# A change to a kernel

A Trainium2 kernel in Tile. Each change is traced through the code before it is run; then its result is given, and at the end why.

## The inputs

From the reference program:

~~~python
D_MODEL = 1024
BATCH = 1
SEQ = 1024
DEPTH = 1
DEC_BATCH = 8
DEC_SEQ = 4
PAST_LEN = 8192
PAGE_SIZE = 128
D_MIX = D_MODEL
D_CONV = D_MIX // 2
CONV_HEADS = 8
D_POOL = D_MIX - D_CONV
POOL_WINDOWS = (2, 4, 8, 16)
N_POOL_GROUPS = len(POOL_WINDOWS)
POOL_GC = D_POOL // N_POOL_GROUPS
POOL_MAX = max(POOL_WINDOWS)
CONV_W = 3
D_IN = 4 * D_CONV + 2 * D_POOL
EPS = 1e-6
kernel_name = "hymba_conv_pool_decoder_step"
_drawn_inputs = setup_inputs
def setup_inputs(seed: int = 0) -> dict:
    key = jax.random.key(seed)
    ks = jax.random.split(key, 12)
    f32 = jnp.float32
    x_prompt = jax.random.normal(ks[0], (BATCH, SEQ, D_MODEL), f32)
    x_sample = jax.random.normal(ks[1], (DEC_BATCH, DEC_SEQ, D_MODEL), f32)
    state_conv = jax.random.normal(ks[2], (DEPTH, DEC_BATCH, CONV_W - 1, D_CONV), f32)
    state_pool = jax.random.normal(ks[3], (DEPTH, DEC_BATCH, POOL_MAX - 1, D_POOL), f32)
    norm_g = 1.0 + 0.02 * jax.random.normal(ks[4], (DEPTH, D_MODEL), f32)
    w_in = jax.random.normal(ks[5], (DEPTH, D_MODEL, D_IN), f32) * D_MODEL ** -0.5
    conv_w = jax.random.normal(ks[6], (DEPTH, CONV_W, D_CONV), f32) * CONV_W ** -0.5
    pool_w = jax.random.normal(ks[7], (DEPTH, N_POOL_GROUPS, POOL_GC, POOL_GC), f32) * POOL_GC ** -0.5
    pool_scale = 1.0 + 0.02 * jax.random.normal(ks[8], (DEPTH, D_POOL), f32)
    w_out = jax.random.normal(ks[9], (DEPTH, D_MIX, D_MODEL), f32) * D_MIX ** -0.5
    final_g = 1.0 + 0.02 * jax.random.normal(ks[10], (D_MODEL,), f32)
    return {"x_prompt": x_prompt, "x_sample": x_sample,
            "state_conv": state_conv, "state_pool": state_pool,
            "norm_g": norm_g, "w_in": w_in, "conv_w": conv_w, "pool_w": pool_w,
            "pool_scale": pool_scale, "w_out": w_out, "final_g": final_g}
def setup_inputs(seed=0):
    import zlib
    import numpy as np
    out = dict(_drawn_inputs(seed))
    spreads = {}
    factors = {}
    for name, (base, spread) in spreads.items():
        noise = np.random.default_rng([zlib.crc32(name.encode()), seed]).standard_normal(out[name].shape)
        drawn = base * np.exp(spread * noise) if base else spread * noise
        out[name] = __import__('jax').numpy.asarray(drawn.astype(out[name].dtype))
    for name, factor in factors.items():
        out[name] = (out[name] * factor).astype(out[name].dtype)
    return out
~~~

## The kernel

This version passes the check below.

~~~python
from contextlib import ExitStack
import concourse.bass as bass
import concourse.tile as tile
from concourse import mybir
from concourse._compat import with_exitstack
F32 = mybir.dt.float32
F32R = mybir.dt.float32r
AF = mybir.ActivationFunctionType
ALU = mybir.AluOpType
ET = mybir.EngineType
P = 128
D = 1024
KD = D // P
KH = KD // 2
SEQ = 1024
NB, NS = 8, 4
NSAMP = NB * NS
TOK = SEQ + NSAMP
NT = 3
TN = TOK // NT
NG = 4
NJ = 4
TAPS = 3
PM = 16
NWARM = 10
EPS = 1e-6
PAIRS = [(("v", 0), ("zb", 0)), (("c", 0), ("u", 0)), (("za", 0), ("b", 0)),
         (("v", 3), ("zb", 3)), (("c", 1), ("u", 1)), (("za", 1), ("b", 1)),
         (("v", 2), ("zb", 2)), (("c", 2), ("u", 2)), (("za", 2), ("b", 2)),
         (("v", 1), ("zb", 1)), (("c", 3), ("u", 3)), (("za", 3), ("b", 3))]
NP = len(PAIRS)
M_ORDER = [t for pair in PAIRS for t in pair]
NF = 2
M_BASE = {"b": 0, "c": 512, "u": 1024, "za": 1536, "v": 2048, "zb": 2560}
E_ORDER = [0, 4, 7, 1, 6, 2, 5, 3]
WF = NF * P + 1
NTT = 5
T0 = NTT * P
TC = TOK - T0
NTOK = (TOK + P - 1) // P
C_CW = 0
C_PS = C_CW + TAPS * NJ
C_CNT = C_PS + NG
C_FG = C_CNT + PM
C_ALL = C_FG + KD
@with_exitstack
def trunk(ctx, tc, xt, xres, xct, w_first, w_in, w_out, pool_w, par, fg, sconv, spool,
          yt, yc_out, nconv_p, npool_p, nconv_s, npool_s):
    nc = tc.nc
    cst = ctx.enter_context(tc.tile_pool(name="cst", bufs=1))
    xp = ctx.enter_context(tc.tile_pool(name="xp", bufs=1))
    wp = ctx.enter_context(tc.tile_pool(name="wp", bufs=1))
    tp = ctx.enter_context(tc.tile_pool(name="tp", bufs=9))
    sp = ctx.enter_context(tc.tile_pool(name="sp", bufs=3))
    sm = ctx.enter_context(tc.tile_pool(name="sm", bufs=2))
    ps = ctx.enter_context(tc.tile_pool(name="ps", bufs=8, space=bass.MemoryType.PSUM))
    cols = [slice(n * TN, (n + 1) * TN) for n in range(NT)]
    both = slice(0, 2 * TN)
    MUL, ADD = ALU.mult, ALU.add
    vt = nc.vector.tensor_tensor
    def tmp(name, dtype=F32):
        return tp.tile([P, TOK], dtype, tag="tmp", name=name)
    def snap(name):
        return sp.tile([P, TN], F32, tag="snap", name=name)
    def bank(name):
        return ps.tile([P, 512], F32, tag="ps", name=name)
    def xtile(tag, name):
        return xp.tile([P, 2, KH, TN], F32R, tag=tag, name=name)
    wz = nc.const_aps.tensor(1.0, [P, 512], mybir.dt.bfloat16)
    pw = bank("warm")
    for _ in range(NWARM):
        nc.tensor.matmul(pw, wz[:, 0:P], wz, start=True, stop=True)
    raw = {2: xp.tile([P, KD, TN], F32, tag="xa", name="raw_2"),
           1: xp.tile([P, KD, TN], F32, tag="xc", name="raw_1"),
           0: xp.tile([P, KD, TN], F32, tag="xd", name="raw_0")}
    wfraw = wp.tile([P, KD, WF], F32, tag="wraw", name="wfraw")
    def load_x(n, k, m):
        nc.sync.dma_start(raw[n][:, k:k + m, :], xt[:, n * KD + k:n * KD + k + m, :])
    for k, m in ((0, 1), (1, 1), (2, 1), (3, 1), (4, 2), (6, 2)):
        nc.sync.dma_start(wfraw[:, k:k + m, :], w_first[:, k:k + m, :])
        load_x(2, k, m)
    for n in (0, 1):
        for k in (0, 4):
            load_x(n, k, 4)
    wraw = {}
    def load_w(p):
        t = wp.tile([P, 4, KH * P], F32, tag="wraw", name=f"wraw_{p}")
        nc.sync.dma_start(t, w_in[:, 2 * p - 2:2 * p].rearrange("p t (h k) c -> p (t h) (k c)", h=2))
        wraw[p] = t
    eps = cst.tile([P, 1], F32, name="eps")
    nc.vector.memset(eps, EPS)
    warm = cst.tile([P, 1], F32, name="warm")
    nc.scalar.activation(warm[:, 0:1], eps, AF.Sqrt)
    ones = tmp("ones")[:, :P]
    nc.vector.memset(ones, 1.0)
    one = cst.tile([P, 1], F32, name="one")
    nc.vector.memset(one, 1.0)
    onesr = cst.tile([P, P], F32R, name="onesr")
    nc.vector.tensor_copy(onesr, ones)
    ident = sm.tile([P, 19 * NB], F32, tag="swin", name="ident")[:, :P]
    nc.gpsimd.memset(ident, 0.0)
    nc.gpsimd.affine_select(out=ident, in_=ident, compare_op=ALU.not_equal, fill=1.0, base=0,
                            pattern=[[-1, P]], channel_multiplier=1)
    ss = cst.tile([P, NTOK], F32, name="ss")
    nc.vector.memset(ss, 1.0)
    part = cst.tile([P, C_ALL], F32, name="part")
    scb = cst.tile([P, NJ, 6 * NB], F32, name="scb")
    spb = cst.tile([P, NG, 19 * NB], F32, name="spb")
    vb = cst.tile([P, PM + TOK], F32, name="vb")
    nc.vector.memset(vb[:, 0:PM], 0.0)
    up = cst.tile([P, 2 + TOK], F32, name="up")
    nc.vector.memset(up[:, 0:2], 0.0)
    ncp = cst.tile([P, NJ, 2], F32, name="ncp")
    npp = cst.tile([P, NG, PM - 1], F32, name="npp")
    R = cst.tile([P, TOK], F32, name="R")
    R2 = cst.tile([P, TOK], F32, name="R2")
    gain = cst.tile([P, KD], F32, name="gain")
    def split2(hi, lo, src):
        nc.scalar.activation(hi, src, AF.Copy)
        nc.vector.tensor_tensor(lo, src, hi.bitcast(F32), op=ALU.subtract)
    def split(dst, src):
        split2(dst[:, 0], dst[:, 1], src)
    A11, A12, A22 = xtile("xe", "A11"), xtile("xf", "A12"), xtile("xg", "A22")
    A21 = xtile("xb", "A21")
    pl = [xtile("xh", "pl_0"), xtile("xi", "pl_1")]
    blocks = {(0, 0): A11, (0, 1): A12, (1, 0): A21, (1, 1): A22, (2, 0): pl[0], (2, 1): pl[1]}
    def split_x(n, k, m):
        dst = blocks[n, k // KH]
        ks = slice(k % KH, k % KH + m)
        split2(dst[:, 0, ks], dst[:, 1, ks], raw[n][:, k:k + m])
    w0 = [wp.tile([P, 2, KH, 2 * P], F32R, tag="wt", bufs=5, name=f"w0_{h}") for h in range(2)]
    def prep_w0(k):
        t, q = w0[k // KH], k % KH
        src, g = wfraw[:, k, :2 * P], wfraw[:, k, 2 * P:]
        nc.scalar.activation(t[:, 0, q], src, AF.Copy, scale=g)
        nc.vector.scalar_tensor_tensor(t[:, 1, q], src, g, t[:, 0, q].bitcast(F32),
                                       op0=ALU.mult, op1=ALU.subtract)
    pm = {}
    def project_first(n, k):
        if k == 0:
            for i in range(2):
                pm[i, n] = bank(f"pm_{i}_{n}")[:, :TN]
        for s, (a, b) in enumerate(((0, 0), (1, 0), (0, 1))):
            for i in range(2):
                nc.tensor.matmul(pm[i, n], w0[k // KH][:, a, k % KH, i * P:(i + 1) * P],
                                 blocks[n, k // KH][:, b, k % KH],
                                 start=k == 0 and s == 0, stop=k == KD - 1 and s == 2)
    unit = {}
    tw = {}
    def gain_w(p):
        for k in range(KD):
            t = wraw[p][:, 0::2] if k < KH else wraw[p][:, 1::2]
            t = t[:, :, k % KH * P:(k % KH + 1) * P]
            nc.scalar.activation(t, t, AF.Copy, scale=gain[:, k:k + 1])
    def make_t(p):
        w = wraw[p]
        t = wp.tile([P, 4, KH * P], F32, tag="tw", name=f"tw_{p}")
        nc.vector.tensor_tensor(t[:, 0:2], w[:, 2:4], w[:, 0::2], op=ALU.subtract)
        nc.vector.tensor_tensor(t[:, 2], w[:, 3], t[:, 0], op=ALU.subtract)
        nc.vector.tensor_tensor(t[:, 3], w[:, 1], t[:, 2], op=ALU.subtract)
        tw[p] = t
    def make_unit(p, u):
        t = wp.tile([P, 2, 2, KH * P], F32R, tag="wt", bufs=5, name=f"w{u}_{p}")
        src = {"a": wraw, "b": wraw, "c": tw, "d": tw}[u][p][:, 0:2 if u in "ac" else 4][:, -2:]
        split(t, src)
        unit[p, u] = t
    WHERE = {"B21": ("a", 1), "B11": ("a", 0), "B12": ("b", 0), "B22": ("b", 1),
             "T1": ("c", 0), "T3": ("c", 1), "T2": ("d", 0), "T4": ("d", 1)}
    def block(pt, p, w, x, first, last):
        u, i = WHERE[w]
        t = unit[p, u]
        seq = [(k, a, b) for k in range(KH) for a, b in ((0, 1), (1, 0))]
        seq += [(k, 0, 0) for k in range(KH)]
        for s, (k, a, b) in enumerate(seq):
            nc.tensor.matmul(pt, t[:, a, i, k * P:(k + 1) * P], x[:, b, k],
                             start=first and s == 0, stop=last and s == len(seq) - 1,
                             skip_group_check=True)
    def load_rows(t, xk):
        nc.sync.dma_start(xk, xres[t * P:(t + 1) * P])
        return xk
    def square_rows(t, xk):
        nc.scalar.activation(xk, xk, AF.Square, accum_out=ss[:, t:t + 1])
    REST = 2 * TN - T0
    def squares_head(acc):
        sh = tmp("sq_h")[:, :KD * REST].rearrange("p (k c) -> p k c", k=KD)
        nc.scalar.activation(sh, raw[1][:, :, TN - REST:], AF.Square)
        return sh
    def sums_head(acc, sh):
        vt(sh[:, :4], sh[:, :4], sh[:, 4:], op=ADD)
        vt(sh[:, :2], sh[:, :2], sh[:, 2:4], op=ADD)
        vt(acc[:, :REST], sh[:, 0], sh[:, 1], op=ADD)
    def squares_last():
        sq = []
        for k in range(0, KD, 3):
            t = tmp(f"sq_{k}").rearrange("p (k c) -> p k c", c=TN)[:, :min(3, KD - k)]
            nc.scalar.activation(t, raw[2][:, k:min(k + 3, KD)], AF.Square)
            sq.append(t)
        return sq
    def sums_last(acc, sq):
        out = acc[:, REST:TC]
        vt(sq[0], sq[0], sq[1], op=ADD)
        vt(sq[0][:, :2], sq[0][:, :2], sq[2], op=ADD)
        yield
        vt(out, sq[0][:, 0], sq[0][:, 1], op=ADD)
        vt(out, out, sq[0][:, 2], op=ADD)
    def sums_rest(acc):
        pt = bank("rest")
        for t in range(NTT, NTOK):
            m = min(P, TOK - t * P)
            i = t - NTT
            nc.tensor.matmul(pt[:m, i:i + 1], acc[:, i * P:i * P + m], one, start=True, stop=True)
        nc.scalar.copy(ss[:, NTT:NTOK - 1], pt[:, :NTOK - 1 - NTT])
        nc.scalar.copy(ss[:NSAMP, NTOK - 1:], pt[:NSAMP, NTOK - 1 - NTT:NTOK - NTT])
    def rows():
        mru = sm.tile([P, 3, NTOK], F32, tag="mru", bufs=1, name="mru")
        ms, r, u = mru[:, 0], mru[:, 1], mru[:, 2]
        nc.vector.tensor_scalar(ms, ss, 1.0 / D, EPS, op0=ALU.mult, op1=ALU.add)
        nc.scalar.activation(u, ms, AF.Sqrt)
        nc.vector.reciprocal(r, u)
        nc.vector.tensor_tensor(u, ms, r, op=ALU.mult)
        nc.vector.tensor_tensor(u, u, r, op=ALU.mult)
        nc.vector.tensor_scalar(u, u, -0.5, 1.5, op0=ALU.mult, op1=ALU.add)
        nc.vector.tensor_tensor(r, r, u, op=ALU.mult)
        rh = sm.tile([P, NTOK], F32R, tag="rh", bufs=1, name="rh")
        nc.scalar.activation(rh, r, AF.Copy)
        vt(u, r, rh.bitcast(F32), op=ALU.subtract)
        dh, dl = (tp.tile([P, TOK], F32R, tag="tmp", name=f"diag_{a}") for a in range(2))
        for t in range(NTOK):
            m = min(P, TOK - t * P)
            nc.scalar.activation(dh[:, t * P:t * P + m], ident[:, :m], AF.Copy, scale=rh[:, t:t + 1].bitcast(F32))
            nc.vector.tensor_scalar(dl[:, t * P:t * P + m], ident[:, :m], u[:, t:t + 1], None, op0=ALU.mult)
        return dh, dl
    def rows_out(diag):
        for n in range(NT):
            pt = bank(f"pr_{n}")[:, :TN]
            for a in (1, 0):
                nc.tensor.matmul(pt, onesr, diag[a][:, cols[n]], start=a == 1, stop=a == 0)
            nc.scalar.copy(R[:, cols[n]], pt)
        nc.scalar.activation(R2, R, AF.Square)
    def sums_row(sums, name):
        w = sums.shape[1]
        pt = bank(f"pr_{name}")[:, :w]
        two = [tp.tile([P, TOK], F32R, tag="tmp", name=f"two_{a}_{name}")[:, :w] for a in range(2)]
        split2(two[0], two[1], sums)
        for a in (1, 0):
            nc.tensor.matmul(pt, onesr, two[a], start=a == 1, stop=a == 0)
        return pt
    def rows_rsqrt(out, pt, name):
        t = tp.tile([P, 512], F32, tag="tmp", name=f"rt_{name}")[:, :pt.shape[1]]
        nc.scalar.activation(t, pt, AF.Sqrt, scale=1.0 / D, bias=eps[:, 0:1])
        nc.vector.reciprocal(out, t)
        nc.vector.scalar_tensor_tensor(t, pt, D * EPS, out, op0=ALU.add, op1=ALU.mult)
        nc.vector.tensor_tensor(t, t, out, op=ALU.mult)
        nc.vector.tensor_scalar(t, t, -0.5 / D, 1.5, op0=ALU.mult, op1=ALU.add)
        nc.vector.tensor_tensor(out, out, t, op=ALU.mult)
    def silu(z):
        nc.scalar.activation(z, z, AF.Silu)
    done = []
    spill = []
    def finish_mix(m, name):
        done.append(m)
        if len(done) < KD:
            d = tc.dram_tile([P, TOK], F32, name=f"spill_{name}")
            nc.sync.dma_start(d, m)
            spill.append(d)
    pooled = {}
    szb = {}
    pws = cst.tile([P, 2, NG, P], F32R, name="pws")
    def after_v(g):
        w = 2 << g
        nc.scalar.copy(spb[:, g, 15 * NB:], vb[:, PM + SEQ:])
        nc.scalar.copy(npp[:, g, :], vb[:, PM + SEQ - 15:PM + SEQ])
        a, sa = vb, spb[:, g, :]
        bufs = [tmp(f"win_{g}_{z}") for z in range(min(g + 1, 2))]
        sbufs = [sm.tile([P, 19 * NB], F32, tag="swin", name=f"swin_{g}_{z}") for z in range(min(g + 1, 2))]
        st = 0
        for l in range(g + 1):
            s = 1 << l
            lo2 = 2 * s
            o, so = bufs[l % 2], sbufs[l % 2]
            nc.vector.tensor_tensor(o[:, lo2:PM + SEQ], a[:, lo2:PM + SEQ], a[:, lo2 - s:PM + SEQ - s], op=ALU.add)
            st += s
            nc.vector.tensor_tensor(so[:, st * NB:], sa[:, st * NB:], sa[:, (st - s) * NB:(19 - s) * NB], op=ALU.add)
            a, sa = o, so
        pt = tmp(f"pl_{g}")
        nc.vector.scalar_tensor_tensor(pt[:, 0:SEQ], a[:, PM:PM + SEQ], 1.0 / w, vb[:, PM:PM + SEQ],
                                       op0=ALU.mult, op1=ALU.subtract)
        nc.vector.scalar_tensor_tensor(pt[:, SEQ:], sa[:, 15 * NB:], 1.0 / w, spb[:, g, 15 * NB:],
                                       op0=ALU.mult, op1=ALU.subtract)
        e = w - 1
        ft = sm.tile([P, PM], F32, tag="first", bufs=1, name=f"first_{g}")
        nc.vector.tensor_tensor(ft[:, :e], a[:, PM:PM + e], part[:, C_CNT:C_CNT + e], op=ALU.mult)
        nc.vector.tensor_tensor(pt[:, 0:e], ft[:, :e], vb[:, PM:PM + e], op=ALU.subtract)
        two = [tmp(f"pooled_{g}_{a}", F32R) for a in range(2)]
        split2(two[0], two[1], pt)
        pooled[g] = two
    def pool_linear(g):
        m = tmp(f"yb_{g}")
        for n in range(NT):
            pt = bank(f"pp_{g}_{n}")
            for s, (a, b) in enumerate(((0, 1), (1, 0), (0, 0))):
                nc.tensor.matmul(pt[:, :TN], pws[:, a, g, :], pooled[g][b][:, cols[n]],
                                 start=(s == 0), stop=(s == 2))
            nc.vector.scalar_tensor_tensor(m[:, cols[n]], pt[:, :TN], part[:, C_PS + g:C_PS + g + 1],
                                           szb[g][:, cols[n]], op0=ALU.mult, op1=ALU.mult)
        finish_mix(m, f"b_{g}")
    keep = {}
    def after_u(j):
        nc.scalar.copy(scb[:, j, 2 * NB:], up[:, 2 + SEQ:])
        nc.scalar.copy(ncp[:, j, :], up[:, SEQ:SEQ + 2])
        yc = tmp(f"yc_{j}")
        cw = [part[:, C_CW + 4 * t + j:C_CW + 4 * t + j + 1] for t in range(TAPS)]
        nc.scalar.activation(yc[:, :SEQ], up[:, 0:SEQ], AF.Copy, scale=cw[0])
        nc.scalar.activation(yc[:, SEQ:], scb[:, j, 0:NSAMP], AF.Copy, scale=cw[0])
        for t in (1, 2):
            nc.vector.scalar_tensor_tensor(yc[:, :SEQ], up[:, t:t + SEQ], cw[t], yc[:, :SEQ],
                                           op0=ALU.mult, op1=ALU.add)
            nc.vector.scalar_tensor_tensor(yc[:, SEQ:], scb[:, j, t * NB:t * NB + NSAMP], cw[t],
                                           yc[:, SEQ:], op0=ALU.mult, op1=ALU.add)
        vt(yc, yc, R, op=MUL)
        keep["yc"] = yc
    def strassen(p, S1, S2, S3, S4, hooks):
        (q, j), (_, _) = PAIRS[p]
        if q == "v":
            left = vb[:, PM:]
            right = szb[j] = tmp(f"szb_{j}")
            scale = R
        elif q == "c":
            left, right = tmp(f"t_{j}"), tmp(f"um_{j}")
            scale = R2
        else:
            left, right = tmp(f"z_{j}"), tmp(f"y_{j}")
            scale = R
        n0, n1, n2 = cols
        def plain(i, name):
            pt = bank(name)[:, :TN]
            block(pt, p, ("B11", "B12")[i], pl[0], True, False)
            block(pt, p, ("B21", "B22")[i], pl[1], False, True)
            return pt
        a = bank(f"a_{p}")[:, :TN]
        s1 = snap(f"s1_{p}")
        block(a, p, "B11", A11, True, False)
        nc.scalar.copy(s1, a)
        b = bank(f"b_{p}")[:, :TN]
        block(b, p, "T2", S2, True, False)
        t1 = snap(f"t1_{p}")
        vt(t1, b, s1, op=ADD)
        c = bank(f"c_{p}")[:, :TN]
        block(c, p, "T1", S1, True, False)
        hooks.get("rest", lambda: None)()
        pL = plain(0, f"l_{p}")
        hooks.get("rows", lambda: None)()
        vt(left[:, n2], pL, scale[:, n2], op=MUL)
        block(a, p, "B21", A12, False, True)
        vt(left[:, n0], a, scale[:, n0], op=MUL)
        block(b, p, "T3", S3, False, False)
        t2 = snap(f"t2_{p}")
        vt(t2, b, s1, op=ADD)
        vt(right[:, n1], c, t2, op=ADD)
        hooks["early"]()
        pR = plain(1, f"r_{p}")
        if q == "v":
            vt(right[:, n2], pR, R[:, n2], op=MUL)
        elif q == "c":
            vt(up[:, 2 + 2 * TN:], pR, left[:, n2], op=MUL)
        else:
            nc.scalar.copy(right[:, n2], pR)
        hooks["middle"]()
        block(b, p, "T4", A22, False, True)
        vt(left[:, n1], b, s1, op=ADD)
        vt(left[:, n1], left[:, n1], scale[:, n1], op=MUL)
        block(c, p, "B22", S4, False, True)
        vt(right[:, n0], c, t1, op=ADD)
        hooks["late"]()
        if q == "v":
            after_v(j)
            vt(right[:, both], right[:, both], R[:, both], op=MUL)
            silu(right)
        elif q == "c":
            vt(up[:, 2:2 + 2 * TN], right[:, both], left[:, both], op=MUL)
            after_u(j)
        else:
            silu(left)
            vt(left, left, keep["yc"], op=MUL)
            vt(right, right, left, op=MUL)
            finish_mix(right, f"a_{j}")
    szb[0] = tmp("szb_0")
    heads = [vb[:, PM:], szb[0]]
    n0, n1, n2 = cols
    with tc.manual_schedule(engines={ET.PE, ET.Activation, ET.DVE, ET.Pool}):
        for k in range(KD):
            prep_w0(k)
            split_x(2, k, 1)
            project_first(2, k)
        nc.vector.tensor_copy(gain.rearrange("p (k o) -> p k o", o=1), wfraw[:, :, 2 * P:])
        load_w(1)
        nc.sync.dma_start(part, par)
        xk = [load_rows(t, q[:, :D]) for t, q in enumerate((R, R2, up[:, 2:]))]
        acc = tmp("acc")
        for n in (0, 1):
            for k in range(0, KD, 2):
                split_x(n, k, 2)
            for k in range(KD):
                project_first(n, k)
        sh = squares_head(acc)
        S1f, S3f, S2f = raw[1][:, KH:], raw[1][:, :KH], raw[0][:, :KH]
        vt(S1f, raw[1][:, :KH], raw[1][:, KH:], op=ADD)
        vt(S3f, raw[0][:, :KH], raw[1][:, :KH], op=ALU.subtract)
        gain_w(1)
        make_unit(1, "a")
        for i in range(2):
            nc.scalar.copy(heads[i][:, n2], pm[i, 2])
        sq = squares_last()
        vt(S2f, S1f, raw[0][:, :KH], op=ALU.subtract)
        make_t(1)
        make_unit(1, "b")
        load_w(2)
        S4f = [tp.tile([P, 2, TN], F32, tag="tmp", name=f"S4f_{h}") for h in range(2)]
        for h in range(2):
            vt(S4f[h], raw[0][:, KH + 2 * h:KH + 2 * h + 2], S2f[:, 2 * h:2 * h + 2], op=ALU.subtract)
        S1 = xtile("xa", "S1")
        split(S1, S1f)
        make_unit(1, "c")
        S3 = xtile("xb", "S3")
        split(S3, S3f)
        x34 = wp.tile([P, 2, D], F32, tag="wt", bufs=5, name="x34")
        xk += [load_rows(t, x34[:, t - 3]) for t in (3, 4)]
        for t in range(3):
            square_rows(t, xk[t])
        for n in (0, 1):
            for i in range(2):
                nc.scalar.copy(heads[i][:, cols[n]], pm[i, n])
        t_0, um = tmp("t_0"), tmp("um_0")
        def plain1(i):
            pt = bank(f"lr{i}_1")[:, :TN]
            block(pt, 1, ("B11", "B12")[i], pl[0], True, False)
            block(pt, 1, ("B21", "B22")[i], pl[1], False, True)
            return pt
        pL = plain1(0)
        pa, pb, pc = (bank(f"{q}_1")[:, :TN] for q in "abc")
        s1, t1, t2 = (snap(f"{q}_1") for q in ("s1", "t1", "t2"))
        block(pa, 1, "B11", A11, True, False)
        nc.scalar.copy(s1, pa)
        pR = plain1(1)
        block(pa, 1, "B21", A12, False, True)
        S2 = xtile("xc", "S2")
        split(S2, S2f)
        make_unit(1, "d")
        S4 = xtile("xd", "S4")
        for h in range(2):
            ks = slice(2 * h, 2 * h + 2)
            split2(S4[:, 0, ks], S4[:, 1, ks], S4f[h])
        nc.scalar.copy(t_0[:, n2], pL)
        block(pb, 1, "T2", S2, True, False)
        vt(t1, pb, s1, op=ADD)
        block(pc, 1, "T1", S1, True, False)
        sums = sums_last(acc, sq)
        gain_w(2)
        make_unit(2, "a")
        nc.scalar.copy(t_0[:, n0], pa)
        next(sums)
        block(pb, 1, "T3", S3, False, False)
        vt(t2, pb, s1, op=ADD)
        vt(um[:, n1], pc, t2, op=ADD)
        make_t(2)
        for t in (3, 4):
            square_rows(t, xk[t])
        vt(up[:, 2 + 2 * TN:], pR, t_0[:, n2], op=MUL)
        make_unit(2, "d")
        block(pb, 1, "T4", A22, False, True)
        vt(t_0[:, n1], pb, s1, op=ADD)
        block(pc, 1, "B22", S4, False, True)
        vt(um[:, n0], pc, t1, op=ADD)
        make_unit(2, "c")
        sums_head(acc, sh)
        for _ in sums:
            pass
        make_unit(2, "b")
        vt(up[:, 2:2 + 2 * TN], um[:, both], t_0[:, both], op=MUL)
    diag = []
    nc.sync.dma_start(scb[:, :, 0:2 * NB], sconv)
    nc.sync.dma_start(spb[:, :, 0:15 * NB], spool)
    def scale_heads():
        vt(up[:, 2:], up[:, 2:], R2, op=MUL)
        after_u(0)
        vt(vb[:, PM:], vb[:, PM:], R, op=MUL)
        vt(szb[0], szb[0], R, op=MUL)
        silu(szb[0])
        pwraw = tmp("pwraw")[:, :NG * P].rearrange("p (g c) -> p g c", c=P)
        nc.sync.dma_start(pwraw, pool_w)
        split(pws, pwraw)
        after_v(0)
    def rest():
        sums_rest(acc)
        diag.extend(rows())
    def rows_2():
        rows_out(diag)
    def pair(p):
        nxt = p + 1 < NP
        def early():
            if nxt:
                load_w(p + 1)
                gain_w(p + 1)
                make_t(p + 1)
                make_unit(p + 1, "a")
        def middle():
            if nxt:
                make_unit(p + 1, "d")
                make_unit(p + 1, "c")
        def late():
            if nxt:
                make_unit(p + 1, "b")
            if p == 2:
                scale_heads()
        hooks = {"early": early, "middle": middle, "late": late}
        if p == 2:
            hooks.update(rest=rest, rows=rows_2)
        strassen(p, S1, S2, S3, S4, hooks)
        if p == 3:
            pool_linear(0)
        if PAIRS[p - 1][0][0] == "v":
            pool_linear(PAIRS[p - 1][0][1])
    with tc.manual_schedule(engines={ET.PE}):
        for p in range(2, NP):
            pair(p)
    nc.sync.dma_start(npool_p, npp)
    nc.sync.dma_start(npool_s, spb[:, :, 4 * NB:])
    nc.sync.dma_start(nconv_p, ncp)
    nc.sync.dma_start(nconv_s, scb[:, :, 4 * NB:])
    wo, mix = {}, {}
    fgt = vb[:, :D]
    nc.sync.dma_start(fgt, fg.partition_broadcast(P))
    WO_TAG = [(wp, "wraw", 1), (wp, "tw", 1), (wp, "wt", 5), (wp, "wt", 5), (wp, "wt", 5),
              (wp, "wt", 5), (wp, "wt", 5), (xp, "xd", 1)]
    MIX_TAG = ["xe", "xc", "xa", "xf", "xb", "xh", "xi", "xg"]
    for k in range(KD):
        pool, tag, bufs = WO_TAG[k]
        wr = tp.tile([P, D], F32, tag="tmp", name=f"woraw_{k}")
        nc.sync.dma_start(wr, w_out[:, k])
        wo[k] = pool.tile([P, 2, D], F32R, tag=tag, bufs=bufs, name=f"wo_{k}")
        split(wo[k], wr)
        if k < KD - 1:
            mr = tmp(f"mixraw_{k}")
            nc.sync.dma_start(mr, spill[k])
        else:
            mr = done[k]
        mix[k] = xp.tile([P, 2, TOK], F32R, tag=MIX_TAG[k], name=f"mix_{k}")
        split(mix[k], mr)
    PASSES = ((1, 0), (0, 1), (0, 0))
    zt = {}
    def load_zt(t):
        zt[t] = tp.tile([P, D], F32, tag="tmp", name=f"zt_{t}")
        nc.sync.dma_start(zt[t], xres[t * P:(t + 1) * P])
    def pieces(t):
        cut = (0, 512, 768, 1024) if t == NTT - 1 else (0, 512, 1024)
        return [(slice(a, b), bank(f"po_{t}_{a}")[:, :b - a]) for a, b in zip(cut, cut[1:])]
    def out_mm(c, pt, t, k):
        for s, (a, b) in enumerate(PASSES):
            nc.tensor.matmul(pt, mix[k][:, b, t * P:(t + 1) * P], wo[k][:, a, c],
                             start=(k == 0 and s == 0), stop=(k == KD - 1 and s == 2))
    def out_tail(t, pcs):
        z = zt[t]
        last = t == NTT - 1
        ss = sm.tile([P, 3], F32, tag="ss", name=f"ss_{t}")
        for i, (c, pt) in enumerate(pcs):
            nc.vector.tensor_tensor(z[:, c], pt, z[:, c], op=ALU.add)
            nc.scalar.activation(pt, z[:, c], AF.Square, accum_out=ss[:, i:i + 1])
        rest = sm.tile([P, 2], F32, tag="rest", name=f"rest_{t}")
        if len(pcs) == 3:
            nc.vector.tensor_tensor(rest[:, 1:2], ss[:, 0:1], ss[:, 1:2], op=ALU.add)
        head = rest[:, 1:2] if len(pcs) == 3 else ss[:, 0:1]
        nc.vector.tensor_scalar(rest[:, 0:1], head, 1.0 / D, EPS, op0=ALU.mult, op1=ALU.add)
        nc.vector.tensor_scalar(rest[:, 1:2], rest[:, 0:1], -0.5, None, op0=ALU.mult)
        if last:
            for c, _ in pcs[:-1]:
                nc.vector.tensor_tensor(z[:, c], z[:, c], fgt[:, c], op=ALU.mult)
            G, H = 384, pcs[-1][0].start
            zg = tp.tile([P, D - H], F32, tag="tmp", name="zg")
            nc.gpsimd.tensor_tensor(zg, z[:, H:], fgt[:, H:], op=ALU.mult)
        i = len(pcs) - 1
        four = sm.tile([P, 4], F32, tag="four", name=f"four_{t}")
        s1, h, r, u = (four[:, q:q + 1] for q in range(4))
        nc.scalar.activation(s1, ss[:, i:i + 1], AF.Sqrt, scale=1.0 / D, bias=rest[:, 0:1])
        nc.vector.scalar_tensor_tensor(h, ss[:, i:i + 1], -0.5 / D, rest[:, 1:2], op0=ALU.mult, op1=ALU.add)
        nc.vector.reciprocal(r, s1)
        nc.vector.tensor_scalar(u, r, r[:, 0:1], h[:, 0:1], op0=ALU.mult, op1=ALU.mult)
        nc.vector.scalar_tensor_tensor(r, u, 1.5, r, op0=ALU.add, op1=ALU.mult)
        rows = slice(t * P, (t + 1) * P)
        if last:
            nc.vector.tensor_scalar(z[:, :G], z[:, :G], r[:, 0:1], None, op0=ALU.mult)
            nc.scalar.activation(z[:, G:H], z[:, G:H], AF.Copy, scale=r[:, 0:1])
            nc.vector.tensor_scalar(z[:, H:], zg, r[:, 0:1], None, op0=ALU.mult)
            nc.sync.dma_start(yt[rows, :G], z[:, :G])
            nc.scalar.dma_start(yt[rows, G:], z[:, G:])
        else:
            nc.vector.scalar_tensor_tensor(z, z, r[:, 0:1], fgt, op0=ALU.mult, op1=ALU.mult)
            nc.sync.dma_start(yt[rows], z)
    zc = {}
    def load_zc(d):
        t = tp.tile([P, 2, TC], F32, tag="tmp", name=f"zc_{d}")
        nc.sync.dma_start(t, xct[:, d:d + 2, :])
        for q in range(2):
            zc[d + q] = t[:, q, :]
        zc[d, 2] = t
    first = [0, 1, 2]
    for t in first:
        load_zt(t)
    pcs = {t: pieces(t) for t in first}
    for k in range(KD):
        for t in first:
            for c, pt in pcs[t]:
                out_mm(c, pt, t, k)
    for t in first:
        out_tail(t, pcs[t])
    for d in range(0, KD, 2):
        load_zc(d)
    accc = R2[:, :TC]
    for d in range(KD):
        pt = bank(f"pc_{d}")[:, :TC]
        for k in range(KD):
            for s, (a, b) in enumerate(PASSES):
                nc.tensor.matmul(pt, wo[k][:, a, d * P:(d + 1) * P], mix[k][:, b, T0:],
                                 start=(k == 0 and s == 0), stop=(k == KD - 1 and s == 2))
        nc.vector.tensor_tensor(zc[d], pt, zc[d], op=ALU.add)
        if d == 0:
            nc.scalar.activation(accc, zc[d], AF.Square)
        else:
            nc.scalar.activation(pt, zc[d], AF.Square)
            nc.vector.tensor_tensor(accc, pt, accc, op=ALU.add)
    def chan_tail():
        rc = R[:, :TC]
        rows_rsqrt(rc, sums_row(accc, "c"), "c")
        for d0, m in ((0, 2), (2, 2), (4, 2), (6, 2)):
            for d in range(d0, d0 + m):
                nc.vector.scalar_tensor_tensor(zc[d], zc[d], part[:, C_FG + d:C_FG + d + 1], rc,
                                               op0=ALU.mult, op1=ALU.mult)
            nc.sync.dma_start(yc_out[:, d0:d0 + m, :], zc[d0, m])
    for t in range(len(first), NTT):
        load_zt(t)
    for t in range(len(first), NTT):
        p2 = pieces(t)
        for i, (c, pt) in enumerate(p2):
            for k in range(KD):
                out_mm(c, pt, t, k)
            if t == len(first) and i == 0:
                chan_tail()
        out_tail(t, p2)
_INS = [
    ("xt", (P, NT * KD, TN)), ("xres", (T0, D)), ("xct", (P, KD, TC)), ("w_first", (P, KD, WF)),
    ("w_in", (P, len(M_ORDER) - NF, KD, P)),
    ("w_out", (P, KD, D)), ("pool_w", (P, NG, P)), ("par", (P, C_ALL)), ("fg", (D,)),
    ("sconv", (P, NJ, 2 * NB)), ("spool", (P, NG, 15 * NB)),
]
_OUTS = [
    ("yt", (T0, D)), ("yc", (P, KD, TC)), ("nconv_p", (P, NJ, 2)), ("npool_p", (P, NG, PM - 1)),
    ("nconv_s", (P, NJ, 2 * NB)), ("npool_s", (P, NG, 15 * NB)),
]
def _lay_out(x_prompt, x_sample, state_conv, state_pool, norm_g, w_in, conv_w, pool_w,
             pool_scale, w_out, final_g):
    import numpy as np
    f = lambda a: np.asarray(a, dtype=np.float32)
    x = np.concatenate([f(x_prompt)[0], f(x_sample).transpose(1, 0, 2).reshape(NSAMP, D)], axis=0)
    xt = x.reshape(NT, TN, KD, P).transpose(3, 0, 2, 1).reshape(P, NT * KD, TN)
    xct = x[T0:].reshape(TC, KD, P).transpose(2, 1, 0)
    w = f(w_in)[0]
    wi = np.stack([
        w[:, M_BASE[q] + i * P:M_BASE[q] + (i + 1) * P].reshape(KD, P, P).transpose(1, 0, 2)
        for q, i in M_ORDER], axis=1)
    wf = np.concatenate([wi[:, :NF].transpose(0, 2, 1, 3).reshape(P, KD, NF * P),
                         f(norm_g)[0].reshape(KD, P).T[:, :, None]], axis=2)
    wo = f(w_out)[0].reshape(KD, P, D)[E_ORDER].transpose(1, 0, 2)
    par = np.concatenate([
        f(conv_w)[0].reshape(TAPS * NJ, P).T,
        f(pool_scale)[0].reshape(NG, P).T,
        np.broadcast_to((1.0 / np.arange(1, PM + 1)).astype(np.float32), (P, PM)),
        f(final_g).reshape(KD, P).T,
    ], axis=1)
    sc = f(state_conv)[0].reshape(NB, 2, NJ, P).transpose(3, 2, 1, 0).reshape(P, NJ, 2 * NB)
    sp = f(state_pool)[0].reshape(NB, 15, NG, P).transpose(3, 2, 1, 0).reshape(P, NG, 15 * NB)
    arrays = dict(xt=xt, xres=x[:T0], xct=xct, w_first=wf, w_in=wi[:, NF:], w_out=wo,
                  pool_w=f(pool_w)[0].transpose(1, 0, 2), par=par, fg=f(final_g), sconv=sc, spool=sp)
    return {f"in_{n}_dram": np.ascontiguousarray(arrays[n]) for n, _ in _INS}
def _give_back(r):
    import numpy as np
    yt, yc, ncp, npp, ncs, nps = (np.asarray(r[f"out_{n}_dram"]) for n, _ in _OUTS)
    c = np.ascontiguousarray
    y = np.concatenate([yt, yc.transpose(2, 1, 0).reshape(TC, D)], axis=0)
    return (
        c(y[:SEQ].reshape(1, SEQ, D)),
        c(y[SEQ:].reshape(NS, NB, D).transpose(1, 0, 2)),
        c(ncp.transpose(2, 1, 0).reshape(1, 1, 2, NJ * P)),
        c(npp.transpose(2, 1, 0).reshape(1, 1, 15, NG * P)),
        c(ncs.reshape(P, NJ, 2, NB).transpose(3, 2, 1, 0).reshape(1, NB, 2, NJ * P)),
        c(nps.reshape(P, NG, 15, NB).transpose(3, 2, 1, 0).reshape(1, NB, 15, NG * P)),
    )
def kernel(**inputs):
    import concourse.bacc as _bacc
    from concourse.bass_utils import run_bass_kernel_spmd as _run
    arrays = _lay_out(**inputs)
    nc = _bacc.Bacc("TRN2", target_bir_lowering=False, num_devices=1, dynamic_dma_scratch_size=1024)
    args = [nc.dram_tensor(f"in_{n}_dram", s, F32, kind="ExternalInput").ap() for n, s in _INS]
    args += [nc.dram_tensor(f"out_{n}_dram", s, F32, kind="ExternalOutput").ap() for n, s in _OUTS]
    with tile.TileContext(nc) as tc:
        trunk(tc, *args)
    r = _run(nc, [arrays], core_ids=[0])
    return _give_back(r.results[0])
~~~

## The check

Each version is built for the chip and then run in the instruction-level simulator with its race detector on. The run must end, and the outputs must be finite and agree with the reference within bounds. A version can fail by a data race, a semaphore race, a deadlock, NaN or inf, wrong values, a read of memory that it has not written, or a refusal by the build. The simulator fills memory that was never written with NaN and refuses most reads of bytes that still belong to an earlier tile. Tile gives a tile its slot at its first write; tiles of one tag take their slots in the order in which the code first writes them, while other ready work may be reordered; a deadlock over slots is found when the kernel is built.

## Change 1, to the kernel above

~~~diff
--- before.py
+++ after.py
@@ -56,7 +56,8 @@
     ps = ctx.enter_context(tc.tile_pool(name="ps", bufs=8, space=bass.MemoryType.PSUM))
     cols = [slice(n * TN, (n + 1) * TN) for n in range(NT)]
     both = slice(0, 2 * TN)
-    MUL, ADD = ALU.mult, ALU.add
+    MUL, ADD, SUB = ALU.mult, ALU.add, ALU.subtract
+    n0, n1, n2 = cols
     vt = nc.vector.tensor_tensor
     def tmp(name, dtype=F32):
         return tp.tile([P, TOK], dtype, tag="tmp", name=name)
@@ -76,12 +77,13 @@
     wfraw = wp.tile([P, KD, WF], F32, tag="wraw", name="wfraw")
     def load_x(n, k, m):
         nc.sync.dma_start(raw[n][:, k:k + m, :], xt[:, n * KD + k:n * KD + k + m, :])
-    for k, m in ((0, 1), (1, 1), (2, 1), (3, 1), (4, 2), (6, 2)):
+    GROUPS = ((0, 1), (1, 2), (3, 2), (5, 3))
+    for k, m in GROUPS:
         nc.sync.dma_start(wfraw[:, k:k + m, :], w_first[:, k:k + m, :])
-        load_x(2, k, m)
-    for n in (0, 1):
-        for k in (0, 4):
-            load_x(n, k, 4)
+        for n in (2, 0):
+            load_x(n, k, m)
+    for k in (0, 4):
+        load_x(1, k, 4)
     wraw = {}
     def load_w(p):
         t = wp.tile([P, 4, KH * P], F32, tag="wraw", name=f"wraw_{p}")
@@ -124,17 +126,20 @@
     A21 = xtile("xb", "A21")
     pl = [xtile("xh", "pl_0"), xtile("xi", "pl_1")]
     blocks = {(0, 0): A11, (0, 1): A12, (1, 0): A21, (1, 1): A22, (2, 0): pl[0], (2, 1): pl[1]}
-    def split_x(n, k, m):
-        dst = blocks[n, k // KH]
-        ks = slice(k % KH, k % KH + m)
-        split2(dst[:, 0, ks], dst[:, 1, ks], raw[n][:, k:k + m])
-    w0 = [wp.tile([P, 2, KH, 2 * P], F32R, tag="wt", bufs=5, name=f"w0_{h}") for h in range(2)]
-    def prep_w0(k):
-        t, q = w0[k // KH], k % KH
-        src, g = wfraw[:, k, :2 * P], wfraw[:, k, 2 * P:]
-        nc.scalar.activation(t[:, 0, q], src, AF.Copy, scale=g)
-        nc.vector.scalar_tensor_tensor(t[:, 1, q], src, g, t[:, 0, q].bitcast(F32),
-                                       op0=ALU.mult, op1=ALU.subtract)
+    def split_x(n, k, g):
+        dst, src = blocks[n, k // KH], raw[n][:, k]
+        hi, lo = (dst[:, a, k % KH] for a in range(2))
+        nc.scalar.activation(hi, src, AF.Copy, scale=g)
+        nc.vector.scalar_tensor_tensor(lo, src, g, hi.bitcast(F32), op0=MUL, op1=SUB)
+    def wtile(i, shape, name, dtype=F32R):
+        return wp.tile(shape, dtype, tag=f"wt{i}", name=name)
+    w0 = [wtile(h, [P, 2, KH, 2 * P], f"w0_{h}") for h in range(2)]
+    def prep_w0(k0, m):
+        for h in range(2):
+            a, b = max(k0, h * KH), min(k0 + m, (h + 1) * KH)
+            if a < b:
+                q = slice(a - h * KH, b - h * KH)
+                split2(w0[h][:, 0, q], w0[h][:, 1, q], wfraw[:, a:b, :2 * P])
     pm = {}
     def project_first(n, k):
         if k == 0:
@@ -146,21 +151,23 @@
                                  blocks[n, k // KH][:, b, k % KH],
                                  start=k == 0 and s == 0, stop=k == KD - 1 and s == 2)
     unit = {}
+    slot = {}
     tw = {}
-    def gain_w(p):
-        for k in range(KD):
-            t = wraw[p][:, 0::2] if k < KH else wraw[p][:, 1::2]
-            t = t[:, :, k % KH * P:(k % KH + 1) * P]
-            nc.scalar.activation(t, t, AF.Copy, scale=gain[:, k:k + 1])
-    def make_t(p):
+    def make_t(p, steps=(0, 1)):
         w = wraw[p]
-        t = wp.tile([P, 4, KH * P], F32, tag="tw", name=f"tw_{p}")
-        nc.vector.tensor_tensor(t[:, 0:2], w[:, 2:4], w[:, 0::2], op=ALU.subtract)
-        nc.vector.tensor_tensor(t[:, 2], w[:, 3], t[:, 0], op=ALU.subtract)
-        nc.vector.tensor_tensor(t[:, 3], w[:, 1], t[:, 2], op=ALU.subtract)
-        tw[p] = t
+        if 0 in steps:
+            tw[p] = wp.tile([P, 4, KH * P], F32, tag="tw", name=f"tw_{p}")
+        t = tw[p]
+        if 0 in steps:
+            vt(t[:, 0:2], w[:, 2:4], w[:, 0::2], op=SUB)
+        if 1 in steps:
+            vt(t[:, 2], w[:, 3], t[:, 0], op=SUB)
+            vt(t[:, 3], w[:, 1], t[:, 2], op=SUB)
     def make_unit(p, u):
-        t = wp.tile([P, 2, 2, KH * P], F32R, tag="wt", bufs=5, name=f"w{u}_{p}")
+        if p not in slot:
+            q = slot[p - 1]
+            slot[p] = {"a": q["spare"], "d": q["a"], "c": q["c"], "b": q["d"], "spare": q["b"]}
+        t = wtile(slot[p][u], [P, 2, 2, KH * P], f"w{u}_{p}")
         src = {"a": wraw, "b": wraw, "c": tw, "d": tw}[u][p][:, 0:2 if u in "ac" else 4][:, -2:]
         split(t, src)
         unit[p, u] = t
@@ -331,7 +338,6 @@
         else:
             left, right = tmp(f"z_{j}"), tmp(f"y_{j}")
             scale = R
-        n0, n1, n2 = cols
         def plain(i, name):
             pt = bank(name)[:, :TN]
             block(pt, p, ("B11", "B12")[i], pl[0], True, False)
@@ -386,51 +392,51 @@
             finish_mix(right, f"a_{j}")
     szb[0] = tmp("szb_0")
     heads = [vb[:, PM:], szb[0]]
-    n0, n1, n2 = cols
     with tc.manual_schedule(engines={ET.PE, ET.Activation, ET.DVE, ET.Pool}):
-        for k in range(KD):
-            prep_w0(k)
-            split_x(2, k, 1)
-            project_first(2, k)
+        for k0, m in GROUPS:
+            prep_w0(k0, m)
+            for k in range(k0, k0 + m):
+                for n in (2, 0):
+                    split_x(n, k, wfraw[:, k, 2 * P:])
+                    project_first(n, k)
         nc.vector.tensor_copy(gain.rearrange("p (k o) -> p k o", o=1), wfraw[:, :, 2 * P:])
+        gk = [gain[:, k:k + 1] for k in range(KD)]
         load_w(1)
         nc.sync.dma_start(part, par)
         xk = [load_rows(t, q[:, :D]) for t, q in enumerate((R, R2, up[:, 2:]))]
+        slot[1] = {"a": 2, "b": 3, "d": 4, "c": 0}
+        slot[2] = {"a": 1, "d": 2, "c": 0, "b": 4, "spare": 3}
         acc = tmp("acc")
-        for n in (0, 1):
-            for k in range(0, KD, 2):
-                split_x(n, k, 2)
-            for k in range(KD):
-                project_first(n, k)
+        for k in range(KD):
+            split_x(1, k, gk[k])
+            project_first(1, k)
         sh = squares_head(acc)
-        S1f, S3f, S2f = raw[1][:, KH:], raw[1][:, :KH], raw[0][:, :KH]
-        vt(S1f, raw[1][:, :KH], raw[1][:, KH:], op=ADD)
-        vt(S3f, raw[0][:, :KH], raw[1][:, :KH], op=ALU.subtract)
-        gain_w(1)
+        S3f, S2f, S1f = raw[1][:, :KH], raw[1][:, KH:], raw[0][:, :KH]
+        vt(S3f, raw[0][:, :KH], raw[1][:, :KH], op=SUB)
         make_unit(1, "a")
+        for k in range(KH):
+            nc.scalar.activation(S3f[:, k], S3f[:, k], AF.Copy, scale=gk[k])
+        for k in range(KH):
+            nc.vector.scalar_tensor_tensor(S2f[:, k], S2f[:, k], gk[KH + k], S3f[:, k], op0=MUL, op1=SUB)
+        make_t(1)
+        make_unit(1, "b")
         for i in range(2):
             nc.scalar.copy(heads[i][:, n2], pm[i, 2])
         sq = squares_last()
-        vt(S2f, S1f, raw[0][:, :KH], op=ALU.subtract)
-        make_t(1)
-        make_unit(1, "b")
-        load_w(2)
-        S4f = [tp.tile([P, 2, TN], F32, tag="tmp", name=f"S4f_{h}") for h in range(2)]
-        for h in range(2):
-            vt(S4f[h], raw[0][:, KH + 2 * h:KH + 2 * h + 2], S2f[:, 2 * h:2 * h + 2], op=ALU.subtract)
-        S1 = xtile("xa", "S1")
-        split(S1, S1f)
-        make_unit(1, "c")
+        make_unit(1, "d")
+        S2 = xtile("xa", "S2")
+        split(S2, S2f)
         S3 = xtile("xb", "S3")
         split(S3, S3f)
-        x34 = wp.tile([P, 2, D], F32, tag="wt", bufs=5, name="x34")
+        make_unit(1, "c")
+        x34 = wtile(1, [P, 2, D], "x34", F32)
         xk += [load_rows(t, x34[:, t - 3]) for t in (3, 4)]
-        for t in range(3):
+        load_w(2)
+        for k in range(KH):
+            nc.vector.scalar_tensor_tensor(S1f[:, k], S1f[:, k], gk[k], S2f[:, k], op0=MUL, op1=ADD)
+        for t in (3, 4, 2):
             square_rows(t, xk[t])
-        for n in (0, 1):
-            for i in range(2):
-                nc.scalar.copy(heads[i][:, cols[n]], pm[i, n])
-        t_0, um = tmp("t_0"), tmp("um_0")
+        t_0, um = tmp("t_0"), up[:, 2:]
         def plain1(i):
             pt = bank(f"lr{i}_1")[:, :TN]
             block(pt, 1, ("B11", "B12")[i], pl[0], True, False)
@@ -443,39 +449,43 @@
         nc.scalar.copy(s1, pa)
         pR = plain1(1)
         block(pa, 1, "B21", A12, False, True)
-        S2 = xtile("xc", "S2")
-        split(S2, S2f)
-        make_unit(1, "d")
+        S1 = xtile("xc", "S1")
+        split(S1, S1f)
+        S4f = [tp.tile([P, 2, TN], F32, tag="tmp", name=f"S4f_{h}") for h in range(2)]
+        for k in range(KH):
+            nc.vector.scalar_tensor_tensor(S4f[k // 2][:, k % 2], raw[0][:, KH + k], gk[KH + k], S2f[:, k],
+                                           op0=MUL, op1=SUB)
+        make_unit(2, "a")
+        for n in (0, 1):
+            for i in range(2):
+                nc.scalar.copy(heads[i][:, cols[n]], pm[i, n])
+        block(pb, 1, "T2", S2, True, False)
+        vt(t1, pb, s1, op=ADD)
         S4 = xtile("xd", "S4")
         for h in range(2):
             ks = slice(2 * h, 2 * h + 2)
             split2(S4[:, 0, ks], S4[:, 1, ks], S4f[h])
+        block(pc, 1, "T1", S1, True, False)
         nc.scalar.copy(t_0[:, n2], pL)
-        block(pb, 1, "T2", S2, True, False)
-        vt(t1, pb, s1, op=ADD)
-        block(pc, 1, "T1", S1, True, False)
-        sums = sums_last(acc, sq)
-        gain_w(2)
-        make_unit(2, "a")
+        make_t(2, (0,))
         nc.scalar.copy(t_0[:, n0], pa)
-        next(sums)
         block(pb, 1, "T3", S3, False, False)
         vt(t2, pb, s1, op=ADD)
         vt(um[:, n1], pc, t2, op=ADD)
-        make_t(2)
-        for t in (3, 4):
+        make_t(2, (1,))
+        make_unit(2, "d")
+        for t in range(2):
             square_rows(t, xk[t])
-        vt(up[:, 2 + 2 * TN:], pR, t_0[:, n2], op=MUL)
-        make_unit(2, "d")
         block(pb, 1, "T4", A22, False, True)
         vt(t_0[:, n1], pb, s1, op=ADD)
+        make_unit(2, "c")
         block(pc, 1, "B22", S4, False, True)
         vt(um[:, n0], pc, t1, op=ADD)
-        make_unit(2, "c")
+        for _ in sums_last(acc, sq):
+            pass
         sums_head(acc, sh)
-        for _ in sums:
-            pass
         make_unit(2, "b")
+        vt(up[:, 2 + 2 * TN:], pR, t_0[:, n2], op=MUL)
         vt(up[:, 2:2 + 2 * TN], um[:, both], t_0[:, both], op=MUL)
     diag = []
     nc.sync.dma_start(scb[:, :, 0:2 * NB], sconv)
@@ -500,7 +510,6 @@
         def early():
             if nxt:
                 load_w(p + 1)
-                gain_w(p + 1)
                 make_t(p + 1)
                 make_unit(p + 1, "a")
         def middle():
@@ -530,14 +539,14 @@
     wo, mix = {}, {}
     fgt = vb[:, :D]
     nc.sync.dma_start(fgt, fg.partition_broadcast(P))
-    WO_TAG = [(wp, "wraw", 1), (wp, "tw", 1), (wp, "wt", 5), (wp, "wt", 5), (wp, "wt", 5),
-              (wp, "wt", 5), (wp, "wt", 5), (xp, "xd", 1)]
+    WO_TAG = [(wp, "wraw"), (wp, "tw")]
+    WO_TAG += [(wp, f"wt{slot[NP - 1][u]}") for u in ("spare", "a", "c", "d", "b")] + [(xp, "xd")]
     MIX_TAG = ["xe", "xc", "xa", "xf", "xb", "xh", "xi", "xg"]
     for k in range(KD):
-        pool, tag, bufs = WO_TAG[k]
+        pool, tag = WO_TAG[k]
         wr = tp.tile([P, D], F32, tag="tmp", name=f"woraw_{k}")
         nc.sync.dma_start(wr, w_out[:, k])
-        wo[k] = pool.tile([P, 2, D], F32R, tag=tag, bufs=bufs, name=f"wo_{k}")
+        wo[k] = pool.tile([P, 2, D], F32R, tag=tag, name=f"wo_{k}")
         split(wo[k], wr)
         if k < KD - 1:
             mr = tmp(f"mixraw_{k}")
~~~

### Trace

1. The diff, hunk by hunk:
- `SUB` is new and `n0, n1, n2` are defined earlier; the later definitions of `n0, n1, n2` go.
- Loads use `GROUPS`; `raw[2]` and `raw[0]` interleave, `raw[1]` comes last.
- `split_x` takes a gain `g` and works one k at a time. `w0` uses tags `wt0`, `wt1`. `prep_w0` no longer scales.
- `slot` maps units to tags `wt0..wt4`; `gain_w` is gone; `make_t` has steps.
- Prologue: S1f and S2f get new formulas and homes, and S3f is now scaled by the gain; S2 goes to `xa`, S3 to `xb`, S1 to `xc`, S4 to `xd`. `x34` goes to `wt1`, `um` becomes `up[:, 2:]`, and the squares and S4f move.
- `early` drops `gain_w`; `WO_TAG` follows `slot`.

2. Loads. The groups (0,1), (1,2), (3,2), (5,3) cover k = 0; 1,2; 3,4; 5,6,7. In group (3,2) `prep_w0` gives h=0 the range a=3, b=4 (q 3:4) and h=1 the range a=4, b=5 (q 0:1). The last group gives h=1 q 1:4. Every w0 slice is written before `project_first` reads it.

3. Is the gain applied exactly once? `split_x` forms hi = g·x and lo = g·x − hi, from `wfraw[:, k, 2 * P:]` ([P,1]) or from `gk[k]`. `gain` is copied from `wfraw` before `gk` is used. Weights are now unscaled everywhere, and x carries the gain in A11, A12, A21, A22 and pl. The [P,1] pointer scalar is a legal operand on VectorE and ScalarE, as the Trainium skill states in its VectorE and ScalarE pages. The row squares need raw x: `squares_head` reads `raw[1]` before S3f overwrites it, and `squares_last` reads the untouched `raw[2]`. This closes.

4. Algebra. Before, S1 = A21+A22, S2 = S1−A11, S3 = A11−A21, S4 = A12−S2. Now S3f = (raw0 low − raw1 low)·g. S2f = raw1 high·g − S3f = A22−A11+A21, the same S2. S1f = raw0 low·g + S2f = A21+A22, the same. S4f = raw0 high·g − S2f, the same. In-place overwrites: S3f lies over A21 raw, which is already split; S2f over A22 raw; S1f over A11 raw, last needed raw by S3f. The values are right.

5. Weight tags. `w0_0` is in wt0, `w0_1` in wt1. Pair 1: a in wt2, b in wt3, d in wt4, c in wt0 (after the last projection). `x34` enters wt1 after `w0_1` is finished. Pair 2: a in wt1, after `square_rows` for t=3,4 is issued; d in wt2, after `block(pa, 1, "B21", ...)`; c in wt0, after T3; b in wt4, after T4. Pair 3: `slot[3]` = a:3, d:1, c:0, b:2, spare:4. In `strassen`, B11 and B21 end before `middle`, T3 ends before `middle`, T4 ends before `late`, and B22 ends before the next `early`. So each old unit's last reader precedes the new writer. Middle and last pairs follow the same pattern. At the end `slot[11]` supplies five distinct tags to `WO_TAG`. Size per tag: 2·2·512·4 = 8192 bytes, x34 2·1024·4 = 8192, w0 2·4·256·4 = 8192. Five of them equal the old five buffers.

6. `wraw` and `tw`. `wraw_1` is read by unit a, `make_t(1)` and unit b, all before `load_w(2)`. `tw_1` is read by units d and c before `make_t(2, (0,))`. Both close.

7. `tmp`, 9 slots. First writes run: ones (freed), szb_0, sh, three sq, two S4f, t_0, acc. Live at most: szb_0, sh, 3 sq, 2 S4f, t_0 = 8, and acc makes 9. It fits.

8. PSUM: six pm banks, then lr0 and a make 8 once warm is free. lr1 needs the pm_*_2 banks, copied to `heads` early. pb is next, while pc comes after the n=0,1 copies in ACT order. Those copies depend on no PE work after the projections. This closes.

9. `um = up[:, 2:]`: row tile t=2 sits there and is squared before `vt(um[:, n1], ...)`. The later product over `both` reads and writes the same range elementwise, as one ascending two-source operation. This closes.

10. Now the x tags, one buffer each. `raw[2]` is xa, `raw[1]` is xc, `raw[0]` is xd.
- S2 in xa: `raw_2`'s last reader is `squares_last`, issued earlier. Fine.
- S3 in xb: A21's last reader is `project_first(1, k)`. Fine.
- S4 in xd: `raw_0` is read by `split(S1, S1f)` and by the S4f loop, both ahead of the S4 split. Fine.
- S1 in xc: is every access to `raw_1` issued before S1's first write? `raw_1` holds S3f = `raw[1][:, :KH]` and S2f = `raw[1][:, KH:]`.

11. The order after `block(pa, 1, "B21", A12, False, True)` is:
`S1 = xtile("xc", "S1")`, `split(S1, S1f)`, then S4f's loop with `raw[0][:, KH + k], gk[KH + k], S2f[:, k]`.
For k=0 that last operand is `raw[1][:, 4]`, bytes of the xc tile. All four trips, k = 0..3, read `raw_1` after S1's first write. In the version before, the S4f subtraction came ahead of every reuse of xc, and S2f then lay in `raw_0`.

12. Follow the waits. S1's first write is `nc.scalar.activation(hi, src, AF.Copy)` on ACT. It needs the only xc slot, which is freed once all accessors of `raw_1`, including the four S4f instructions on DVE, are finished. The DVE order is fixed by `manual_schedule(engines={ET.PE, ET.Activation, ET.DVE, ET.Pool})`: S1's lo subtract, then S4f k=0..3. The lo subtract reads `hi.bitcast(F32)`, which ACT has not written. Thus ACT hi waits for the release of `raw_1`, the release waits for S4f, S4f stands behind DVE lo, and lo waits for ACT hi. The cycle is closed.

13. Could other work slip S4f ahead? DVE is a manually ordered engine in this block, so no. Could a second xc buffer help? The pool has `bufs=1` and `xtile` passes no count, so there is none here.

14. Weighing: gains, algebra, weight slots, tmp and banks all close. The xc slot cycle is independent of timing and is met when slots are assigned. The forecast is a deadlock over slots found at build, ahead of any value being computed.

Verdict before the run: it deadlocks (chance of passing: 3 in 100).

### Result

The version deadlocked.

~~~text
DeadlockException: Deadlock detected!
Tile wraw_3_764 (needed by I-765, InstDMACopy from kernel.py::90) is waiting for a slot of tag 'wraw' of pool 'wp' (bufs=1); all of that tag's slots are held by wraw_2_406.
Tile S1_497 (needed by I-498, InstActivation from kernel.py::121) is waiting for a slot of tag 'xc' of pool 'xp' (bufs=1); all of that tag's slots are held by raw_1_88.
If the tiles on a line above must be live at the same time, raise bufs= for their tag or give some of them another tag.
  line 712, in kernel: with tile.TileContext(nc) as tc:
~~~

## Trying a fix

Step 12 found this fault: S1_497, written by I-498, waits for the xc slot held by raw_1_88, which the later S4f loop still reads. The wraw_3_764 line (I-765) follows from it, since wraw_2_406 has stalled readers. The S4f loop must precede S1.

~~~diff
--- before.py
+++ after.py
@@ -450,10 +450,10 @@
         pR = plain1(1)
         block(pa, 1, "B21", A12, False, True)
-        S1 = xtile("xc", "S1")
-        split(S1, S1f)
         S4f = [tp.tile([P, 2, TN], F32, tag="tmp", name=f"S4f_{h}") for h in range(2)]
         for k in range(KH):
             nc.vector.scalar_tensor_tensor(S4f[k // 2][:, k % 2], raw[0][:, KH + k], gk[KH + k], S2f[:, k],
                                            op0=MUL, op1=SUB)
+        S1 = xtile("xc", "S1")
+        split(S1, S1f)
         make_unit(2, "a")
         for n in (0, 1):
~~~

All readers of raw_1 then precede the first write of S1, so the xc slot can be released; S1f lies in raw_0, which S4 takes only later. The tmp first writes keep their order and the peak of 9. The wraw wait should vanish, since both units and make_t of pair 2 precede load_w(3). The remaining risk is a second slot or PSUM fault that the first one hid, which the recount does not show. Chance of passing: 88 in 100.

The patched version passed the check.

The run confirms that with the S4f loop ahead of `split(S1, S1f)` the build ends and the values agree; nothing was run on a chip. The patch cures the fault and gives up no part of the change. S4f could also stand anywhere between the S2f writes and S1. The forecast's "the peak of 9" is too high for the prologue: in program order S4f is read before t_0's first write, so at most 7 `tmp` tiles are live.

## Why change 1 failed

By the check's text, a tile takes its slot at its first write; the slot is free again only when every accessor of the previous tile is done. With one buffer, none of those accessors may therefore wait for that write, whether through an engine's fixed order or through data. The change put S2f into `raw_1`, and the S4f loop that reads it stood on DVE behind S1's lo subtract, which waits for that write. Before the change, `xc` held S1f and S3f, and both were split into `xa` and `xb` before S2 took `xc`; S2f lay in `raw_0`, whose `xd` slot S4 took last.

On a chip. The build stops while the instructions are being ordered, so no program exists and nothing reaches a chip.

The trace in hindsight. Steps 10 to 12 decided it, and they hold. Two side steps contain false statements, and neither changes the forecast. Step 8 says "Those copies depend on no PE work after the projections"; on ACT the n=0,1 copies stand behind `nc.scalar.copy(s1, pa)`, which needs the B11 block. Step 7 lists the first write of szb_0 ahead of sh, but `squares_head` writes sh before `nc.scalar.copy(heads[i][:, n2], pm[i, 2])` first writes szb_0. Its count of nine is also too high: the S4 split has already read both S4f tiles when t_0 and acc are first written. It also leaves out the diag and later tiles. The patched version's pass settles the doubts on gains, algebra, weight tags, `tmp` and banks for this check.

To carry over. When a change moves an intermediate into another single-buffer tile, list every later read of that tile, under all its aliases, and confirm that none of them waits for the first write of the next tile of that tag, through data or through the fixed order of an engine. Placing every such read ahead of that write in the code is a simple way to ensure it.
